# A change to a kernel

A Trainium2 kernel in Tile. Each change is traced through the code before it is run; then its result is given, and at the end why.

## The inputs

From the reference program:

~~~python
D_MODEL = 1024
BATCH = 1
SEQ = 512
DEPTH = 1
CHUNK = 64
EPS = 1e-6
RWKV_HEAD = 64
RWKV_HEADS = 8
RWKV_WIDTH = RWKV_HEADS * RWKV_HEAD
DECAY_LORA = 64
ICLR_LORA = 64
GATE_LORA = 128
GN_EPS = 64e-5
MLSTM_HEADS = 4
MLSTM_DK = 64
MLSTM_DV = 128
MLSTM_QK = MLSTM_HEADS * MLSTM_DK
MLSTM_WIDTH = MLSTM_HEADS * MLSTM_DV
CONV_WIDTH = 4
GATE_SOFTCAP = 15.0
MIX_WIDTH = RWKV_WIDTH + MLSTM_WIDTH
RWKV_COLS = 3 * RWKV_WIDTH + DECAY_LORA + ICLR_LORA + GATE_LORA
MLSTM_COLS = 2 * MLSTM_QK + 2 * MLSTM_WIDTH + 2 * MLSTM_HEADS
IN_COLS = RWKV_COLS + MLSTM_COLS
N_GROUPS = 4
EXPERTS_PER_GROUP = 8
N_EXPERTS = N_GROUPS * EXPERTS_PER_GROUP
TOP_K = 2
D_EXPERT = 256
D_CONV = D_MODEL
CONV_WIDTH_2 = 31
SSM_EXPAND = 2
D_INNER = SSM_EXPAND * D_MODEL
HEAD_DIM = 64
N_SSM_HEADS = D_INNER // HEAD_DIM
D_STATE = 128
SSM_CONV_WIDTH = 4
D_XBC = D_INNER + 2 * N_GROUPS * D_STATE
D_FF = ((8 * D_MODEL // 3 + 255) // 256) * 256
NORM_EPS = 1e-6
LN_EPS = 1e-5
def setup_inputs(seed=0):
    out = dict(first_inputs(seed))
    for name, value in second_inputs(seed + 1).items():
        if name != "x":
            out[name + "_2"] = value
    return out
def setup_inputs(seed=0):
    import zlib
    import numpy as np
    out = dict(_drawn_inputs(seed))
    spreads = {}
    factors = {'ada_b': 4.462,
     'mix_norm_w': 7.935,
     'rwkv_w_up': 22.04,
     'rwkv_k_k': 200.0,
     'rwkv_k_a': 4.494,
     'rwkv_gn_w': 64.0,
     'rwkv_gn_b': 200.0,
     'mlstm_conv_b': 200.0,
     'mlstm_i_b': 64.0,
     'mlstm_hn_w': 64.0,
     'ffn_norm_w': 31.816,
     'moe_b_group': 64.0,
     'moe_b_router': 64.0,
     'b_ada_mix_2': 5.571,
     'conv_dw_b_2': 8.0,
     'conv_ln_w_2': 3.976,
     'conv_ln_b_2': 35.732,
     'ssm_conv_b_2': 8.0,
     'd_skip_2': 8.0,
     'ssm_norm_w_2': 3.068,
     'b_ada_ffn_2': 4.781,
     'rwkv_w0': 8.0,
     'mlstm_conv_w': 8.0,
     'mlstm_f_b': 8.0}
    for name, (base, spread) in spreads.items():
        noise = np.random.default_rng([zlib.crc32(name.encode()), seed]).standard_normal(out[name].shape)
        drawn = base * np.exp(spread * noise) if base else spread * noise
        out[name] = __import__('jax').numpy.asarray(drawn.astype(out[name].dtype))
    for name, factor in factors.items():
        out[name] = (out[name] * factor).astype(out[name].dtype)
    return out
~~~

## The kernel

This version passes the check below. Parts that the changes do not touch are left out, as marked.

~~~python
import math
from contextlib import ExitStack, contextmanager
import concourse.bass as bass
import concourse.tile as tile
from concourse import mybir
from concourse._compat import with_exitstack
F32 = mybir.dt.float32
F32R = mybir.dt.float32r
I32 = mybir.dt.int32
AF = mybir.ActivationFunctionType
ALU = mybir.AluOpType
AX = mybir.AxisListType
PSUM = bass.MemoryType.PSUM
DRAM = bass.MemoryType.DRAM
# ... lines 15 to 17 left out
class Kern:
    def __init__(self, ctx, tc, a):
        self.ctx, self.tc, self.nc, self.a = ctx, tc, tc.nc, a
        self.pc = self.pg = ctx.enter_context(tc.tile_pool(name="const", bufs=1))
# ... lines 22 to 24 left out
        self.ps = ctx.enter_context(tc.tile_pool(name="psum", bufs=1, space=PSUM))
        self.pd = ctx.enter_context(tc.tile_pool(name="dram", bufs=1, space=DRAM))
        self.cols, self.rows = {}, {}
# ... lines 28 to 32 left out
    def stage(self, name, **nb):
        with self.tc.tile_pool(name=name, bufs=1, reuse_waits="tile") as pool:
# ... lines 35 to 39 left out
    def right(self, name):
        with self.tc.tile_pool(name=name, bufs=1, side="right", reuse_waits="tile") as pool:
# ... lines 42 to 62 left out
    def u(self, shape=(128, 512), dt=F32, name="u"):
        return self.pb.tile(list(shape), dt, name=name, tag="u2", bufs=self.nb["u2"])
    def v4(self, shape, dt=F32, name="v"):
        return self.pb.tile(list(shape), dt, name=name, tag="v4", bufs=self.nb["v4"])
    def half(self, shape, dt=F32, name="half"):
        return self.pr.tile(list(shape), dt, name=name, tag="h8", bufs=1)
    def r(self, shape, dt=F32, name="r", bufs=1):
        return self.pb.tile(list(shape), dt, name=name, tag="r_" + name, bufs=bufs)
    def big(self, shape=(128, 8, 512), dt=F32, name="big"):
        return self.pg.tile(list(shape), dt, name=name, tag="big", bufs=2)
    def keep(self, shape, dt=F32, name="keep"):
        self.uid += 1
        return self.pg.tile(list(shape), dt, name="%s_%d" % (name, self.uid))
    def mm(self, shape=(128, 512), name="mm"):
        return self.ps.tile(list(shape), F32, name=name, tag="mm", bufs=3)
    def pt(self, shape=(128, 512), name="pt"):
        return self.ps.tile(list(shape), F32, name=name, tag="pt", bufs=5)
# ... lines 80 to 84 left out
    def fetch(self, d):
        t = self.u(name="fetch")
        self.nc.gpsimd.dma_start(t, d)
        return t
    def consts(self):
        nc, pc = self.nc, self.pc
# ... lines 91 to 93 left out
        self.ident = pc.tile([128, 128], F32, name="ident")
        g.affine_select(self.ident, self.ones, pattern=[[1, 128]], base=0, channel_multiplier=-1,
                        compare_op=ALU.is_equal, fill=0.0)
        self.eps = pc.tile([128, 1], F32, name="eps")
        g.memset(self.eps, 1e-6)
        self.mhalf = pc.tile([128, 16], F32, name="mhalf")
        g.memset(self.mhalf, -0.5)
    def sheet(self, items, pool, q=None):
# ... lines 102 to 116 left out
        for t, rows, parts in groups:
# ... lines 118 to 122 left out
            for name, d0, a0, n, r in parts:
                for i in range(n):
                    self.cols[name, d0 + i] = c[:, a0 + i:a0 + i + 1]
                if n == r:
                    self.cols[name] = c[:, a0:a0 + n]
    DEEP = dict(wraw=8, whi=5, wlo=5)
    def wload(self, w, n0, width, k0=0, nk=NK, deep=False):
        m = nk * width
        if deep:
            get = lambda t, dt: self.pm.tile([128, 1024], dt, name="m" + t, tag="m" + t, bufs=self.DEEP[t])
# ... lines 133 to 138 left out
    def wcut(self, block):
        raw, get, m, width = block
        hi, lo = get("whi", F32R), get("wlo", F32R)
        self.nc.scalar.activation(hi[:, :m], raw[:, :m], AF.Copy)
        self.nc.vector.tensor_tensor(lo[:, :m], raw[:, :m], hi[:, :m].bitcast(F32), op=ALU.subtract)
# ... lines 144 to 160 left out
    def split(self, hi, lo, src):
        self.nc.scalar.activation(hi, src, AF.Copy)
        self.nc.vector.tensor_tensor(lo, src, hi.bitcast(F32), op=ALU.subtract)
# ... lines 164 to 172 left out
    def silu_c(self, name):
        t = self.keep([128, 8], name="silu")
        self.nc.scalar.activation(t, self.cols[name], AF.Silu)
# ... lines 176 to 178 left out
        V = nc.vector
# ... lines 180 to 191 left out
    def ada_cols(self, cs, w, n0, bias, name, scale_by=None):
        nc = self.nc
        c = self.cols[name] = self.keep([128, 8], name="ada")
# ... lines 195 to 199 left out
        nc.vector.tensor_tensor(c, p, bias, op=ALU.add)
        if scale_by is not None:
            nc.vector.scalar_tensor_tensor(c, c, 1.0, scale_by, op0=ALU.add, op1=ALU.mult)
        yield
    def ada_now(self, cs, w, n0, bias, name, k0, kn, scale_by=None):
        nc = self.nc
        Te = nc.tensor
        if k0 == 0:
            self.cols[name] = self.keep([128, 8], name="ada")
        c, width = self.cols[name], kn * 128
        p = self.mm([1, width], name="adar")
# ... lines 211 to 219 left out
        nc.scalar.activation(r, p, AF.Copy)
        yield
        pc = self.pt([128, kn], name="adap")
        for j in range(kn):
            Te.matmul(pc[:, j:j + 1], r[:, j * 128:(j + 1) * 128], self.ones[0:1, 0:1], start=True, stop=True)
        s = slice(k0, k0 + kn)
        nc.vector.tensor_tensor(c[:, s], pc, bias[:, s], op=ALU.add)
        if scale_by is not None:
            nc.vector.scalar_tensor_tensor(c[:, s], c[:, s], 1.0, scale_by[:, s], op0=ALU.add, op1=ALU.mult)
        yield
    def ada_row(self, cs, w, n0, b, name, scale_by=None):
# ... lines 231 to 233 left out
        dst = self.pd.tile([1, 1024], F32, name="row_" + name)
        for h in range(2):
# ... lines 236 to 242 left out
            if scale_by is not None:
# ... lines 244 to 247 left out
        self.rows[name] = dst
        yield
    def row(self, name):
        r = self.v4([128, 1024], name="row")
        self.nc.gpsimd.dma_start(r, self.rows[name].to_broadcast([128, 1024]))
        return r
    def rstd(self, xs):
        nc = self.nc
        st = self.pb.tile([128, 4], F32, name="rstd", tag="stat", bufs=8)
        for j in range(2):
            junk = self.u(name="junk")
            nc.scalar.activation(junk, xs[j], AF.Square, accum_out=st[:, j:j + 1])
        nc.vector.tensor_tensor(st[:, 2:3], st[:, 0:1], st[:, 1:2], op=ALU.add)
        nc.vector.tensor_scalar(st[:, 2:3], st[:, 2:3], 1.0 / 1024, 1e-6, op0=ALU.mult, op1=ALU.add)
        nc.gpsimd.tensor_tensor(st[:, 3:4], st[:, 2:3], self.mhalf[:, 0:1], op=ALU.pow)
        return st[:, 3:4]
    def to_features(self, xs):
        out = []
        for k in range(NK):
            p = self.pt(name="xtp")
            for t in range(NT):
                self.nc.tensor.transpose(p[:, t * 128:(t + 1) * 128],
                                         xs[t][k // 4][:, (k % 4) * 128:(k % 4 + 1) * 128], self.ident)
# ... lines 271 to 273 left out
            else:
                self.nc.scalar.activation(h, p, AF.Copy)
            out.append(h)
        return out
    def modulate(self, xT, R, scale, shift, keep=False):
        hi, lo = self.big(dt=F32R, name="hhi"), self.big(dt=F32R, name="hlo")
        self.modulate_part(hi, lo, range(NK), xT, R, scale, shift, keep)
        return hi, lo
    def modulate_part(self, hi, lo, ks, xT, R, scale, shift, keep=False):
        nc = self.nc
        for k in ks:
            src, s, b = xT[k], scale[:, k:k + 1], shift[:, k:k + 1]
            x = self.u(name="xm") if keep else src
            nc.vector.scalar_tensor_tensor(x, src, s, R, op0=ALU.mult, op1=ALU.mult)
            nc.scalar.activation(hi[:, k], x, AF.Identity, bias=b)
            nc.vector.scalar_tensor_tensor(lo[:, k], x, b, hi[:, k].bitcast(F32), op0=ALU.add, op1=ALU.subtract)
    def spread(self, col4):
        p = self.pt(name="spread")
        for t in range(NT):
            self.nc.tensor.matmul(p[:, t * 128:(t + 1) * 128], col4[:, t:t + 1].to_broadcast([128, 128]), self.ident,
                                  start=True, stop=True)
        return p
    def residual(self, xsrc, w, y, gate, dst=None, nk=NK, features=True, dstT=None, logits=None, mul=None, back=False,
                 each=None):
        nc = self.nc
        Te = nc.tensor
# ... lines 300 to 302 left out
        for j in range(4):
            c0 = j * 256
            ps = [self.mm([128, 2, 256], name="pres") for _ in range(2)]
            ks = list(range(0, nk, 4))
            for n, k0 in enumerate(reversed(ks) if back else ks):
                kn = min(4, nk - k0)
                hi, lo = self.wblock(w, c0, 256, k0, kn)
                for t in range(NT):
                    s = slice(t * 128, (t + 1) * 128)
                    for k in range(kn):
                        xh, xl = y[0][k0 + k][:, s], y[1][k0 + k][:, s]
                        first = n == 0 and k == 0 and t % 2 == 0
                        last = n == len(ks) - 1 and k == kn - 1
                        o = ps[t // 2][:, t % 2]
                        Te.matmul(o, xh, hi[:, k], start=first, stop=False, skip_group_check=True)
                        Te.matmul(o, xl, hi[:, k], start=False, stop=False, skip_group_check=True)
                        Te.matmul(o, xh, lo[:, k], start=False, stop=last, skip_group_check=True)
                self.pump(2)
                if each is not None:
# ... lines 322 to 324 left out
            for i in range(2):
# ... lines 326 to 328 left out
                nc.vector.tensor_tensor(y_, ps[i], g, op=ALU.mult)
                nc.vector.tensor_tensor(x, x, y_, op=ALU.add)
                for t in range(2):
                    nc.scalar.activation(y_[:, t], x[:, t], AF.Square, accum_out=ss[:, j, 2 * i + t:2 * i + t + 1])
                if dst is not None:
# ... lines 334 to 336 left out
            for k in range(2 * j, 2 * j + 2):
# ... lines 338 to 340 left out
                for t in range(NT):
                    Te.transpose(p[:, t * 128:(t + 1) * 128],
                                 row[t // 2][:, t % 2, (k % 2) * 128:(k % 2 + 1) * 128], self.ident)
# ... lines 344 to 346 left out
                else:
                    nc.scalar.activation(h, p, AF.Copy)
                xT.append(h)
                if dstT is not None:
                    nc.gpsimd.dma_start(dstT[k], h)
                if logits is not None:
# ... lines 353 to 356 left out
            if mul is not None and j < 3:
# ... lines 358 to 361 left out
        nc.gpsimd.tensor_tensor(ss[:, 5], ss[:, 4], self.mhalf[:, 0:4], op=ALU.pow)
        return pieces, ss[:, 5], xT
    def log1pexp(self, out, z, sign):
        V, A = self.nc.vector, self.nc.scalar
        sh = [128, z.shape[1], z.shape[2]]
# ... lines 367 to 369 left out
        A.activation(e, e, AF.Exp, scale=-1.0)
        V.tensor_scalar(w, e, 2.0, None, op0=ALU.add)
        V.reciprocal(w, w)
        V.tensor_tensor(w, w, e, op=ALU.mult)
        V.tensor_tensor(w2, w, w, op=ALU.mult)
        cs = [2.0 / (2 * k + 1) for k in range(9)]
        V.tensor_scalar(p, w2, cs[8], cs[7], op0=ALU.mult, op1=ALU.add)
# ... lines 377 to 379 left out
        V.tensor_tensor(p, p, w, op=ALU.mult)
        if sign > 0:
            V.scalar_tensor_tensor(out, z, 0.0, p, op0=ALU.max, op1=ALU.add)
        else:
            V.scalar_tensor_tensor(out, z, 0.0, p, op0=ALU.min, op1=ALU.subtract)
def vec(ap):
    return ap.rearrange("o (r c) -> (o r) c", c=128)
def taps(ap):
    return ap.rearrange("o j (r c) -> (o j r) c", c=128)
class RWKV:
    HEADS = (slice(0, 64), slice(64, 128))
    PACE = 1
    def __init__(self, K, h, w_in):
        self.K, self.h, self.w = K, h, w_in
# ... lines 394 to 404 stand in the diff
            g.memset(self.mhead[q, q.start:q.stop], 1.0)
        self.mlow = P("rw_low", 64)
# ... lines 407 to 414 stand in the diff
        self.om = P("rw_om", 14)
        nc.vector.tensor_scalar(self.om, K.cols["mu"], -1.0, 1.0, op0=ALU.mult, op1=ALU.add)
        self.oka = P("rw_oka", 4)
        nc.vector.tensor_scalar(self.oka, K.cols["k_a"], -1.0, 1.0, op0=ALU.mult, op1=ALU.add)
        self.pick8 = pc.tile([128, 4, 8], F32, name="rw_pick8")
        g.memset(self.pick8, 1.0 / 64)
        for h, q in enumerate(self.HEADS):
            g.affine_select(self.pick8[q], self.pick8[q], pattern=[[2, 4], [-1, 8]], base=h, channel_multiplier=0,
                            compare_op=ALU.is_equal, fill=0.0)
        self.l8 = P("rw_l8", 1)
        g.memset(self.l8, 8.0 * math.log(2.0))
        self.pcs = pc.tile([128, 4, 8], F32, name="rw_pc")
        self.lora = [K.u(name="lora") for _ in range(2)]
        for j, n in enumerate(("rwkv_w_up", "rwkv_a_up")):
            g.memset(self.lora[j], 0.0)
            nc.sync.dma_start(self.lora[j][j * 64:j * 64 + 64], K.a[n][0])
    def shifted(self, i, name, out=None):
        K, nc = self.K, self.K.nc
        wb = K.wblock(self.w, i * 128, 128)
        p = K.mm(name="pin")
        K.proj_f(p, wb, 0, 128, self.h)
        u = K.u([128, 8, 64], name=name) if out is None else out
        p3 = p.rearrange("p (c t) -> p c t", t=64)
        mu = K.cols["mu"][:, i:i + 1]
        nc.scalar.activation(u, p3, AF.Copy, scale=self.om[:, i:i + 1])
# ... lines 440 to 443 left out
    def project(self):
        K, nc = self.K, self.K.nc
        V, A, Te = nc.vector, nc.scalar, nc.tensor
# ... lines 447 to 450 left out
        for p in range(4):
            for j, (lst, b) in enumerate(((sg, "w0"), (al, "a0"))):
                ps = K.pt(name="plora")
                Te.matmul(ps, self.lora[j][:, p * 128:(p + 1) * 128], t, start=True, stop=True)
                o = K.u(name="sg")
                A.activation(o, ps, AF.Sigmoid, bias=K.cols[b][:, p:p + 1])
# ... lines 457 to 461 left out
        for p in range(4):
            uk = flat(self.shifted(4 + p, "uk"))
            sq = K.u(name="sq")
            A.activation(sq, uk, AF.Square, scale=K.cols["k_k"][:, p:p + 1])
            ps = K.pt(name="pn2")
            Te.matmul(ps, self.mhead, sq, start=True, stop=True)
            V.tensor_scalar(sq, ps, 1e-24, None, op0=ALU.max)
            uks.append(uk)
            rns.append(sq)
        for p in range(4):
            A.activation(rns[p], rns[p], AF.Ln, scale=65536.0)
        self.q5, self.bv = [], []
        c3 = lambda x: x.rearrange("p (c t) -> p c t", t=64)
        for p in range(4):
            c1 = lambda n: K.cols[n][:, p:p + 1]
            q5 = K.pr.tile([128, 8, 5, 64], F32, name="q5", tag="q5", bufs=4)
            uk, kk = uks[p], rns[p]
            A.activation(kk, kk, AF.Exp, scale=-0.5, bias=self.l8)
# ... lines 480 to 482 left out
            Pt = K.pr.tile([128, 8, 65], F32, name="P", tag="Ppad", bufs=2)
            nc.gpsimd.memset(Pt[:, :, 0:1], 1.0)
            A.activation(Pt[:, :, 1:65], c3(L), AF.Exp, scale=-DECAY)
            iP = K.u(name="iP")
            A.activation(iP, L, AF.Exp, scale=DECAY)
# ... lines 488 to 500 left out
            Te.matmul(pb, self.mhead, k2, start=True, stop=True)
# ... lines 502 to 506 left out
    def pair(self, out, lhsT, rhs, start=True, stop=True):
        for s in self.HEADS:
            self.K.nc.tensor.matmul(out[s], lhsT[s], rhs[s], start=start, stop=stop)
    def solve(self):
        K, nc = self.K, self.K.nc
        V, A_, g = nc.vector, nc.scalar, nc.gpsimd
        self.AT = AT = K.half([128, 32, 64], name="AT")
        for p in range(4):
            for hf in range(2):
                ps = K.pt([128, 4, 64], name="pA")
                m = p * 8 + hf * 4
                for i in range(4):
                    q5 = self.q5[p][:, hf * 4 + i]
                    self.pair(ps[:, i], q5[:, 2], q5[:, 1])
                A_.activation(AT[:, m:m + 4], ps, AF.Copy)
            yield
        A = K.v4([128, 32, 32], name="Amat")
# ... lines 524 to 531 left out
        for s in range(31):
# ... lines 533 to 535 left out
            V.tensor_tensor(T[:, s + 1:, :s + 1], T[:, s + 1:, :s + 1], tmp[:, :n, :s + 1], op=ALU.subtract)
            yield
    def join(self):
        K, nc = self.K, self.K.nc
        V, g = nc.vector, nc.gpsimd
        AT, T, qs = self.AT, self.T, self.qs
        DD = K.big([128, 2, 32, 64], name="DD")
        Dm, DT = DD[:, 0], DD[:, 1]
        self.TT = TT = K.big([128, 32, 128], name="TT")
        for z in (Dm, DT, TT):
            g.memset(z, 0.0)
        yield
        for q, f in qs:
            V.transpose(DT[q, :, f].rearrange("p m t -> p t m"), T[q])
            V.transpose(Dm[q, :, f].rearrange("p m t -> p t m"), T[q].rearrange("p t s -> p s t"))
            yield
        low = self.mlow[:, None, :].to_broadcast([128, 8, 64])
        for p in range(4):
            m = slice(p * 8, p * 8 + 8)
            ps = K.pt([128, 8, 64], name="pX")
            for c in range(8):
                self.pair(ps[:, c], AT[:, p * 8 + c], Dm[:, p * 8 + c])
            X = K.u([128, 8, 64], name="X")
            V.tensor_tensor(X, ps, low, op=ALU.mult)
            yield
            pT = K.pt([128, 8, 64], name="pTT")
            for c in range(8):
                self.pair(pT[:, c], X[:, c], DT[:, p * 8 + c])
            for q in self.HEADS:
                V.tensor_tensor(TT[q, m, q], DT[q, m], pT[q], op=ALU.subtract)
            yield
    def scan(self):
        K, nc = self.K, self.K.nc
        V, A, Te, g = nc.vector, nc.scalar, nc.tensor, nc.gpsimd
        tile = lambda n, w=128, b=4: K.pr.tile([128, w], F32, name=n, tag="rw_" + n, bufs=b)
        self.Y = [K.u(name="yr") for _ in range(4)]
        NX = 4
        x4s, bts = [], []
        for i in range(NX):
            x4 = K.u([128, 4, 128], name="x4")
            bt = K.pr.tile([128, 128], F32, name="rw_bt%d" % i)
            for q in self.HEADS:
# ... lines 578 to 584 left out
        def prep(n):
# ... lines 586 to 592 left out
            for i, x in enumerate((b, kx, vx)):
                Te.transpose(g1[:, i * 128:(i + 1) * 128], x, K.ident)
            s1 = tile("s1", 384, 5)
            A.activation(s1, g1, AF.Copy)
# ... lines 597 to 600 left out
            MT = tile("MT", 128, 5)
            V.tensor_tensor(MT.rearrange("p (a b) -> p a b", a=2), g2[:, 0:2],
                            self.incl[:, None, :].to_broadcast([128, 2, 64]), op=ALU.mult)
            for q in self.HEADS:
                V.tensor_tensor(BT[q, q], g2[q, 2], self.strict[q], op=ALU.mult)
            units[n] = [s1, MT, al, BT, None, None, None]
        def first(n):
            c, p = divmod(n, 4)
            s1, MT, al, BT = units[n][:4]
            q1 = K.mm([128, 512], name="pq1")
# ... lines 611 to 615 left out
            A.activation(R1, o, AF.Copy)
            units[n][4:6] = [q1, R1]
        def second(n):
# ... lines 619 to 622 left out
            SA = tile("SA")
            A.activation(SA, o, AF.Copy, scale=-1.0)
            units[n][6] = SA
        def third(n):
            c, p = divmod(n, 4)
            s1, MT, _, _, q1, _, SA = units.pop(n)
# ... lines 629 to 638 left out
            if c < 7:
                Sn = tile("St", 128, 6)
                pcc = self.pcs[:, p, c:c + 1]
                if c:
                    StP = tile("StP", 128, 3)
                    A.activation(StP, St[p], AF.Copy, scale=pcc)
# ... lines 645 to 648 left out
            V.tensor_copy(self.Y[p][:, c * 64:(c + 1) * 64], qy)
# ... lines 650 to 666 left out
        for _ in self.finish(1):
            pass
    def finish(self, half):
        K, nc = self.K, self.K.nc
        V, A, Te = nc.vector, nc.scalar, nc.tensor
        c = slice(half * 256, half * 256 + 256)
        if half == 0:
            self.gup = K.u(name="gup")
            nc.gpsimd.dma_start(self.gup, K.a["rwkv_g_up"][0])
            self.gd = K.fetch(self.gd)
            self.bv = [K.fetch(b) for b in self.bv]
            yield
        sqs = []
# ... lines 680 to 687 stand in the diff
            A.activation(sq, y, AF.Square)
            sqs.append(sq)
            yield
        pv = K.pt([8, 256], name="pvar")
        for p in range(4):
            Te.matmul(pv, self.pick8[:, p], sqs[p], start=(p == 0), stop=(p == 3))
        vr = K.u([8, 256], name="vrow")
        V.tensor_copy(vr, pv)
        yield
        pvt = K.pt([128, 2, 8], name="pvt")
        for t in range(2):
            Te.transpose(pvt[:, t], vr[:, t * 128:(t + 1) * 128], K.ident[0:8, 0:8])
        rs = K.u([128, 2, 2, 8], name="rs")
        V.tensor_scalar(rs[:, 0], pvt, 64e-5, None, op0=ALU.add)
        nc.gpsimd.tensor_tensor(rs[:, 1].rearrange("p t h -> p (t h)"), rs[:, 0].rearrange("p t h -> p (t h)"),
                                K.mhalf, op=ALU.pow)
        wide = []
        for t in range(2):
            w = K.u([128, 8, 64], name="rsw")
            A.activation(w, rs[:, 1, t, :, None].to_broadcast([128, 8, 64]), AF.Copy)
            wide.append(w.rearrange("p h j -> p (h j)"))
        yield
        for p in range(4):
            y = self.Y[p][:, c]
            pr = K.pt([128, 2, 128], name="prs")
            for t in range(2):
                Te.matmul(pr[:, t], wide[t][:, p * 128:(p + 1) * 128], K.ident, start=True, stop=True)
            V.tensor_tensor(y, y, pr.rearrange("p t c -> p (t c)"), op=ALU.mult)
            V.tensor_scalar(y, y, K.cols["gn_w"][:, p:p + 1], K.cols["gn_b"][:, p:p + 1], op0=ALU.mult, op1=ALU.add)
            V.tensor_tensor(y, y, self.bv[p][:, c], op=ALU.add)
            pg = K.pt([128, 256], name="pgate")
            Te.matmul(pg, self.gup[:, p * 128:(p + 1) * 128], self.gd[:, c], start=True, stop=True)
            V.tensor_tensor(y, y, pg, op=ALU.mult)
            yield
class MLSTM:
# ... lines 723 to 732 stand in the diff
                        compare_op=ALU.is_ge, fill=-30000.0)
        self.gb = pc.tile([128, 8], F32, name="ml_gb")
        for j, n in enumerate(("mlstm_i_b", "mlstm_f_b")):
            nc.sync.dma_start(self.gb[:, j * 4:j * 4 + 4], K.a[n].to_broadcast([128, 4]))
    def proj(self, c0, width=128):
        K = self.K
        wb = K.wblock(self.w, 1792 + c0, width)
        p = K.mm(name="pin")
        K.proj_f(p[0:width], wb, 0, width, self.h)
        K.pump(3, 1)
        return p
    def project(self):
        K, nc = self.K, self.K.nc
        V, A, Te = nc.vector, nc.scalar, nc.tensor
# ... lines 747 to 749 left out
        gt = K.pc.tile([128, 4, 8], F32, name="gt")
        pT = K.pt([128, 4, 8], name="pgt")
        for t in range(4):
            Te.transpose(pT[:, t], gf[:, t * 128:(t + 1) * 128], K.ident[0:8, 0:8])
        V.tensor_tensor(gt, pT, self.gb[:, None, :].to_broadcast([128, 4, 8]), op=ALU.add)
        A.activation(gt, gt, AF.Tanh, scale=1.0 / 15)
        V.tensor_scalar(gt, gt, 15.0, None, op0=ALU.mult)
        K.log1pexp(gt[:, :, 4:8], gt[:, :, 4:8], sign=-1.0)
        self.gates = []
        for j in range(2):
            pj = K.pt([4, 512], name="prow")
            for t in range(4):
                Te.transpose(pj[:, t * 128:(t + 1) * 128], gt[:, t, j * 4:j * 4 + 4], K.ident)
            gj = K.u([4, 512], name="grow")
            V.tensor_copy(gj, pj)
            self.gates.append(gj)
        self.decays()
        self.qk = []
        for i in range(4):
            p = self.proj(i * 128)
            acc = K.u(name="qk")
            w = lambda j: K.cols["cw"][:, j * 4 + i:j * 4 + i + 1]
            A.activation(acc, p, AF.Identity, scale=w(3), bias=K.cols["cb"][:, i:i + 1])
            for j in range(3):
                d = 3 - j
# ... lines 775 to 781 stand in the diff
                hi, lo = K.wblock(self.w, 2304 + j * 256, 256, kh * 4, 4)
                for t in range(4):
                    s = slice(t * 128, (t + 1) * 128)
                    o = ps[t // 2][:, t % 2]
                    for k in range(4):
                        xh, xl = self.h[0][:, kh * 4 + k, s], self.h[1][:, kh * 4 + k, s]
                        Te.matmul(o, xh, hi[:, k], start=(kh == 0 and k == 0 and t % 2 == 0), stop=False,
                                  skip_group_check=True)
                        Te.matmul(o, xl, hi[:, k], start=False, stop=False, skip_group_check=True)
# ... lines 791 to 797 stand in the diff
            A.activation(o, self.proj(1024 + i * 128), AF.Sigmoid)
            self.o.append(K.spill(o))
    def decays(self):
        K, nc = self.K, self.K.nc
        V, Te = nc.vector, nc.tensor
        li, lf = self.gates
        row = lambda n: K.u([4, 512], name=n)
        m, cb, r0, r13, r2 = (row(n) for n in ("m", "cb", "R0", "R13", "R2"))
        rows = [r0, r13[:, 0:384], r2[:, 0:256], r13[:, 384:512]]
        V.tensor_tensor_scan(m, lf, li, 0.0, op0=ALU.add, op1=ALU.max)
        one = K.ones[0:4, 0:1]
        for s in range(4):
            n = 512 - 128 * s
            V.tensor_tensor_scan(rows[s], one.to_broadcast([4, n]), lf[:, s * 128:], 0.0, op0=ALU.mult, op1=ALU.add)
# ... lines 812 to 883 stand in the diff
    K.sheet([("c", vec(a["c"])), ("c2", vec(a["c_2"])), ("ada_b", vec(a["ada_b"])), ("nw", vec(a["mix_norm_w"]))], K.pg, nc.sync)
    cs, cs2 = K.silu_c("c"), K.silu_c("c2")
    K.cs2 = cs2
    ada_w, ada_b = a["ada_w"][0], K.cols["ada_b"]
    part = lambda j: ada_b[:, j * 8:(j + 1) * 8]
    xs = []
    for t in range(NT):
        xs.append([K.u(name="x") for _ in range(2)])
        for j in range(2):
            nc.sync.dma_start(xs[t][j], a["x"][0, t * 128:(t + 1) * 128, j * 512:(j + 1) * 512])
    rs = K.keep([128, 4], name="rs0")
    for t in range(NT):
        V.tensor_copy(rs[:, t:t + 1], K.rstd(xs[t]))
    xT = K.to_features(xs)
    R = K.spread(rs)
    h = K.big(dt=F32R, name="hhi"), K.big(dt=F32R, name="hlo")
    kn = 2
    for k0 in range(0, 8, kn):
        gens = [K.ada_now(cs, ada_w, 1024, part(1), "scale_m", k0, kn, K.cols["nw"]),
                K.ada_now(cs, ada_w, 0, part(0), "shift_m", k0, kn)]
        for _ in range(2):
            for g in gens:
                next(g)
        K.modulate_part(*h, range(k0, k0 + kn), xT, R, K.cols["scale_m"], K.cols["shift_m"])
    K.sheet([
# ... lines 909 to 911 left out
        ("gn_w", vec(a["rwkv_gn_w"])), ("gn_b", vec(a["rwkv_gn_b"])), ("hn_w", vec(a["mlstm_hn_w"])),
        ("cb", vec(a["mlstm_conv_b"])), ("cw", taps(a["mlstm_conv_w"])),
    ], K.pc)
# ... lines 915 to 922 left out
    K.later(K.ada_cols(cs2, w2, 1024, K.cols["b2"][:, 8:16], "scale_m2", K.cols["nw2"]))
    K.later(K.ada_cols(cs2, w2, 0, K.cols["b2"][:, 0:8], "shift_m2"))
    K.later(K.ada_row(cs2, w2, 2048, a["b_ada_mix_2"][0:1, 2048:3072], "gate_m2"))
    with K.right("rwkv") as K.pr:
# ... lines 927 to 933 left out
        Y = {}
        K.later(rw.join(), 1)
        ml.mix(Y)
# ... lines 937 to 940 left out
        for p in range(4):
            Y[p] = rw.Y[p]
        for k in range(7, -1, -1):
            K.split(yhi[:, k], ylo[:, k], Y[k])
        K.drain()
    his, los = ([y[:, k] for k in range(8)] for y in (yhi, ylo))
    x1 = [K.pd.tile([128, 512], F32, name="x1_%d" % k) for k in range(NK)]
    moe = MoE(K, x1)
    K.pm = K.late.enter_context(K.right("moe_weights"))
# ... lines 950 to 953 left out
    pieces, rstd, _ = K.residual(a["x"][0], a["w_out"][0], (his, los), gate, dstT=x1, logits=(pl, moe.wr), mul=scr,
# ... lines 955 to 958 left out
class MoE:
    CAP = 64
    def __init__(self, K, x1):
        self.K, self.x1 = K, x1
        self.ahead = []
    def router(self):
        K, nc, a = self.K, self.K.nc, self.K.a
        V, G, Te = nc.vector, nc.gpsimd, nc.tensor
        self.rev = K.keep([128, 32], name="rev")
        G.iota(self.rev, pattern=[[-1, 32]], base=32, channel_multiplier=0, allow_small_or_imprecise_dtypes=True)
        self.io = K.keep([128, 64], name="io64")
        G.iota(self.io, pattern=[[1, 64]], base=1, channel_multiplier=0, allow_small_or_imprecise_dtypes=True)
        self.e64 = K.keep([128, 32], name="e64")
        G.iota(self.e64, pattern=[[self.CAP, 32]], base=0, channel_multiplier=0, allow_small_or_imprecise_dtypes=True)
        self.before = K.pc.tile([128, 128], F32, name="before")
        G.affine_select(self.before, K.ones, pattern=[[1, 128]], base=0, channel_multiplier=-1,
                        compare_op=ALU.is_gt, fill=0.0)
        K.sheet([("scale_f", vec(K.rows["scale_f"])), ("shift_f", vec(K.rows["shift_f"]))], K.pc)
# ... lines 977 to 979 left out
        br = K.pc.tile([128, 36], F32, name="br")
# ... lines 981 to 983 left out
        for k in range(8):
            Te.matmul(p, K.cols["shift_f"][:, k:k + 1].to_broadcast([128, 128]), wr[:, k], start=(k == 0), stop=(k == 7))
        self.lc = K.pc.tile([128, 36], F32, name="lconst")
        V.tensor_tensor(self.lc, p, br, op=ALU.add)
        V.tensor_tensor(wr, wr, K.cols["scale_f"][:, :, None].to_broadcast([128, 8, 36]), op=ALU.mult)
    def first_max(self, vals, n, name):
        K, V = self.K, self.K.nc.vector
# ... lines 991 to 994 left out
        V.tensor_tensor(eq, vals, mx.to_broadcast(sh), op=ALU.is_equal)
        rev = self.rev[:, None, 32 - n:].to_broadcast(sh)
        V.tensor_tensor(eq, eq, rev, op=ALU.mult)
# ... lines 998 to 1000 left out
        V.tensor_tensor(oh, rev, t.to_broadcast(sh), op=ALU.is_equal)
        return oh, mx
    def take(self, pieces, rstd, pl, scr, shr):
        K, nc = self.K, self.K.nc
        V, A, G, Te = nc.vector, nc.scalar, nc.gpsimd, nc.tensor
# ... lines 1006 to 1028 left out
    def route(self, lg):
        K, nc = self.K, self.K.nc
        V, A, Te = nc.vector, nc.scalar, nc.tensor
# ... lines 1032 to 1036 left out
        sel = K.r([128, 4, 8], name="sel")
        V.tensor_reduce(sel, t4.rearrange("p t g j -> p t j g"), axis=AX.X, op=ALU.add)
        o1, m1 = self.first_max(sel, 8, "o1")
        sel2 = K.r([128, 4, 8], name="sel2")
        V.scalar_tensor_tensor(sel2, o1, -1e30, sel, op0=ALU.mult, op1=ALU.add)
# ... lines 1042 to 1048 left out
        V.tensor_tensor(M, O[0], O[1], op=ALU.add)
        self.later = (gl, gm, m1, m2, O)
        return M
    def rank(self, M):
        K, nc = self.K, self.K.nc
        V, Te = nc.vector, nc.tensor
        pr = K.pt([128, 5, 32], name="prank")
        flat = lambda x: x.rearrange("p t e -> p (t e)")
        Te.matmul(flat(pr[:, 0:4]), self.before, flat(M), start=True, stop=False, skip_group_check=True)
        for n in range(3, -1, -1):
            Te.matmul(flat(pr[:, 4 - n:5]), K.ones, flat(M[:, 0:n + 1]), start=False, stop=(n == 0),
                      skip_group_check=True)
        self.rm = K.keep([128, 4, 32], name="rankm")
        V.scalar_tensor_tensor(self.rm, pr[:, 0:4], 1.0, M, op0=ALU.add, op1=ALU.mult)
        self.pr = pr
    def weigh(self):
        K, nc = self.K, self.K.nc
        V, A = nc.vector, nc.scalar
        gl, gm, m1, m2, O = self.later
        rank = K.r([128, 5, 32], name="rank")
        V.tensor_copy(rank, self.pr)
# ... lines 1070 to 1074 left out
        ex = K.r([128, 4, 4], name="ex")
        V.tensor_tensor(ex, gl, gm.to_broadcast([128, 4, 4]), op=ALU.subtract)
        A.activation(ex, ex, AF.Exp)
        gw = K.r([128, 4, 1], name="gw")
        V.tensor_reduce(gw[:, :, 0], ex, axis=AX.X, op=ALU.add)
# ... lines 1080 to 1082 left out
        V.tensor_tensor(e, m2, m1, op=ALU.subtract)
        A.activation(e, e, AF.Exp)
        w1 = K.r([128, 4, 1], name="w1")
        V.tensor_scalar(w1, e, 1.0, None, op0=ALU.add)
# ... lines 1087 to 1090 left out
        V.tensor_scalar(fits, rank, float(self.CAP), None, op0=ALU.is_lt)
        slot = K.r([128, 4, 32], name="slot")
        V.tensor_tensor(slot, rank, self.e64[:, None, :].to_broadcast([128, 4, 32]), op=ALU.add)
        V.tensor_tensor(slot, slot, fits, op=ALU.mult)
# ... lines 1095 to 1115 left out
    def onehot(self, g):
        K = self.K
        oh = K.pm.tile([128, 4, 4, 64], F32R, name="oh", tag="oh", bufs=1)
        self.ohi = K.nc.vector.tensor_tensor(oh, self.io[:, None, None, :].to_broadcast([128, 4, 4, 64]),
                                             self.rm[:, :, 4 * g:4 * g + 4, None].to_broadcast([128, 4, 4, 64]),
                                             op=ALU.is_equal).ins
        return oh
    def gather(self, g):
        K, nc = self.K, self.K.nc
        V, A, Te = nc.vector, nc.scalar, nc.tensor
        oh = self.oh
        xs = K.pb.tile([128, 8, 4, 2, 64], F32R, name="xs", tag="xs", bufs=2)
        for part, src in enumerate((self.hhi, self.hlo)):
            for k2 in range(4):
# ... lines 1130 to 1135 left out
                A.activation(xs[:, k2 * 2:k2 * 2 + 2, :, part], p, AF.Copy)
# ... lines 1137 to 1174 left out
    def experts(self):
        K, nc, a = self.K, self.K.nc, self.K.a
        V, A, G, Te = nc.vector, nc.scalar, nc.gpsimd, nc.tensor
# ... lines 1178 to 1187 left out
        for e in range(32):
# ... lines 1189 to 1223 left out
            def tail(e=e, ah=ah, al=al, wds=wds):
                yo = K.v4([64, 1024], name="yo")
                for j in range(2):
                    pd = K.mm([64, 512], name="pdn")
# ... lines 1228 to 1237 left out
    def overflow(self):
        K, nc, a = self.K, self.K.nc, self.K.a
        V, A, Te = nc.vector, nc.scalar, nc.tensor
# ... lines 1241 to 1243 left out
        with K.tc.If(most > self.CAP):
# ... lines 1245 to 1255 left out
            for e in range(32):
                act = []
                R = K.spread(self.over[:, :, e])
                for f in range(2):
                    ps = []
# ... lines 1261 to 1279 left out
    def combine(self, x3):
        K, nc = self.K, self.K.nc
        V, A, G, Te = nc.vector, nc.scalar, nc.gpsimd, nc.tensor
# ... lines 1283 to 1298 left out
        sq = None
        for t in range(NT):
# ... lines 1301 to 1313 left out
            sq = K.v4([128, 8, 128], name="sq")
# ... lines 1315 to 1318 left out
        rows = K.u([2, 512], name="srow")
# ... lines 1320 to 1346 left out
class Mixer2:
    def __init__(self, K, xsrc, h):
        self.K, self.x, self.h = K, xsrc, h
        a, nc, pc, g = K.a, K.nc, K.pc, K.nc.gpsimd
# ... lines 1351 to 1357 left out
        g.affine_select(self.tri, K.ones, pattern=[[1, 128]], base=0, channel_multiplier=-1,
                        compare_op=ALU.is_ge, fill=0.0)
        self.mean = pc.tile([128, 128], F32, name="mean1024")
# ... lines 1361 to 1372 left out
        K = self.K
# ... lines 1374 to 1378 left out
        K, nc = self.K, self.K.nc
# ... lines 1380 to 1394 left out
        K, nc = self.K, self.K.nc
        V, A = nc.vector, nc.scalar
# ... lines 1397 to 1418 left out
        V, G = self.K.nc.vector, self.K.nc.gpsimd
# ... lines 1420 to 1422 left out
    def conv_norm(self):
        K, nc = self.K, self.K.nc
        V, A, Te = nc.vector, nc.scalar, nc.tensor
        self.his, self.los = [], []
        pm = K.pt(name="pmean")
        Te.matmul(pm, self.mean, self.sum, start=True, stop=True)
        ss = self.sum
        for i in range(8):
# ... lines 1431 to 1433 left out
            else:
                sq = K.u(name="sq")
# ... lines 1436 to 1439 left out
        rs = K.spread(self.rsqrt4(self.rg[:, 4], self.col_sums(ss), 1024, 1e-5))
# ... lines 1441 to 1451 left out
        K, nc = self.K, self.K.nc
        V, A = nc.vector, nc.scalar
# ... lines 1454 to 1480 left out
        K, nc = self.K, self.K.nc
        V, A = nc.vector, nc.scalar
# ... lines 1483 to 1485 left out
        A.activation(c, p, AF.Identity, scale=w(3), bias=K.cols["sb"][:, i:i + 1])
# ... lines 1487 to 1491 left out
        K = self.K
# ... lines 1493 to 1507 left out
    def steps(self):
        K, nc = self.K, self.K.nc
        V, A, Te = nc.vector, nc.scalar, nc.tensor
# ... lines 1511 to 1519 left out
        sm = lambda n: K.pc.tile([128, 4, 32], F32, name=n)
        self.dt, da, self.acs, self.wd, self.et = sm("ss_dt"), sm("ss_da"), sm("ss_acs"), sm("ss_wd"), sm("ss_et")
        V.tensor_tensor(self.dt, pT, self.dtb[:, None, :].to_broadcast([128, 4, 32]), op=ALU.add)
        K.log1pexp(self.dt, self.dt, sign=1.0)
# ... lines 1524 to 1544 left out
    def ssd(self, g, tiles):
        K, nc = self.K, self.K.nc
        V, A, Te = nc.vector, nc.scalar, nc.tensor
# ... lines 1548 to 1557 left out
        pcb = K.pt([128, 4, 128], name="pcb")
        for c in range(4):
            Te.matmul(pcb[:, c], ch(B, c), ch(C, c), start=True, stop=True)
        cb = K.u([128, 4, 128], name="cbm")
        V.tensor_tensor(cb, pcb, self.tri[:, None, :].to_broadcast([128, 4, 128]), op=ALU.mult)
        Es, eas = [], []
        def decays(i):
# ... lines 1565 to 1572 left out
            for hh in range(2):
                for c in range(4):
                    h = 2 * i + hh
                    A.activation(E[:, hh, c], E[:, hh, c], AF.Relu, scale=-1.0,
                                 bias=self.acs[:, c, 8 * g + h:8 * g + h + 1])
# ... lines 1578 to 1607 left out
        for i in range(4):
# ... lines 1609 to 1611 left out
            pd, po = K.pt(name="pyd"), K.pt(name="pyo")
# ... lines 1613 to 1633 left out
        rs = K.spread(self.rsqrt4(self.rg[:, g], self.col_sums(ss), 512, 1e-6))
# ... lines 1635 to 1641 left out
        K, nc, a = self.K, self.K.nc, self.K.a
        V, A, Te = nc.vector, nc.scalar, nc.tensor
# ... lines 1644 to 1670 left out
def second_mixer(K, x3, h):
# ... lines 1672 to 1690 left out
    _, rstd, xT = K.residual(x3, a["w_out_2"][0], (mh, ml), gate, x4)
    return x4, K.modulate(xT, K.spread(rstd), K.cols["scale_f2"], K.cols["shift_f2"])
def second_ffn(K, x4, h, dst):
    a, nc = K.a, K.nc
    V, A = nc.vector, nc.scalar
# ... lines 1696 to 1700 left out
    for i in range(22):
        ps = []
# ... lines 1703 to 1709 left out
        V.tensor_tensor(s, s, ps[1], op=ALU.mult)
# ... lines 1711 to 1714 left out
    pieces, rstd, _ = K.residual(x4, a["w_ffn_down_2"][0], (his, los), gate, None, nk=22, features=False)
# ... lines 1716 to 1725 left out
    K = Kern(ctx, tc, a)
# ... lines 1727 to 1745 left out
_OUTS = [((1, 512, 1024), "float32")]
def kernel(**inputs):
# ... lines 1748 to 1759 left out
    shape, dtype = _OUTS[0]
# ... lines 1761 to 1765 left out
~~~

## The check

Each version is built for the chip and then run in the instruction-level simulator with its race detector on. The run must end, and the outputs must be finite and agree with the reference within bounds. A version can fail by a data race, a semaphore race, a deadlock, NaN or inf, wrong values, a read of memory that it has not written, or a refusal by the build. The simulator fills memory that was never written with NaN and refuses most reads of bytes that still belong to an earlier tile. Tile gives a tile its slot at its first write; tiles of one tag take their slots in the order in which the code first writes them, while other ready work may be reordered; a deadlock over slots is found when the kernel is built. The race detector takes semaphore waits and drains, with what follows from them, as order. Queue order serves between TensorE's matmuls and transposes, except in the row-tile case below; on another engine it does not order a compute instruction's write after an earlier compute instruction's read, whatever the distance. It also counts as data races, when nothing orders them, two engines on one PSUM bank and 32-partition quadrant, reads included; two matmuls from different row tiles of one tiling mode into one bank and quadrant; and two Pool instructions in which different Q7 cores both read or both write the same 16 partitions, the cores being counted from each operand's start partition. A wait on an engine's compute instruction covers its earlier compute instructions. Most reads of SBUF or PSUM bytes last written under another tensor's name are refused, padding included.

## Change 1, to the kernel above

~~~diff
--- before.py
+++ after.py
@@ -394,11 +394,11 @@
         nc, pc = K.nc, K.pr
         g = nc.gpsimd
         P = lambda n, w=128: pc.tile([128, w], F32, name=n)
-        self.strict, self.incl = P("rw_strict", 64), P("rw_incl", 64)
-        for m, op in ((self.strict, ALU.is_gt), (self.incl, ALU.is_ge)):
-            g.memset(m, 1.0)
-            for q in self.HEADS:
-                g.affine_select(m[q], m[q], pattern=[[1, 64]], base=0, channel_multiplier=-1, compare_op=op, fill=0.0)
+        m = P("rw_causal", 65)
+        self.strict, self.incl = m[:, 0:64], m[:, 1:65]
+        g.memset(m, 1.0)
+        for q in self.HEADS:
+            g.affine_select(m[q], m[q], pattern=[[1, 65]], base=0, channel_multiplier=-1, compare_op=ALU.is_gt, fill=0.0)
         self.mhead = P("rw_head")
         g.memset(self.mhead, 0.0)
         for q in self.HEADS:
@@ -407,8 +407,6 @@
         g.memset(self.mlow, 0.0)
         for q in self.HEADS:
             g.memset(self.mlow[q.start + 32:q.stop, 0:32], 1.0)
-        self.mean = P("rw_mean")
-        g.tensor_scalar(self.mean, self.mhead, 1.0 / 64, 0.0, op0=ALU.mult, op1=ALU.add)
         self.rst = P("rw_rst", 512)
         g.memset(self.rst, 1.0)
         g.memset(self.rst.rearrange("p (c t) -> p c t", t=64)[:, :, 0:1], 0.0)
@@ -680,8 +678,8 @@
         for p in range(4):
             y = self.Y[p][:, c]
             pm = K.pt([128, 256], name="pmean")
-            Te.matmul(pm, self.mean, y, start=True, stop=True)
-            V.tensor_tensor(y, y, pm, op=ALU.subtract)
+            Te.matmul(pm, self.mhead, y, start=True, stop=True)
+            V.scalar_tensor_tensor(y, pm, -1.0 / 64, y, op0=ALU.mult, op1=ALU.add)
             if p % 2 == 0:
                 sq2 = K.u([128, 2, 256], name="sq")
             sq = sq2[:, p % 2]
@@ -723,10 +721,6 @@
     def __init__(self, K, h, w_in):
         self.K, self.h, self.w = K, h, w_in
         nc, pc, g = K.nc, K.pc, K.nc.gpsimd
-        self.pick = pc.tile([128, 4, 4], F32, name="ml_pick")
-        g.memset(self.pick, 1.0)
-        g.affine_select(self.pick, self.pick, pattern=[[1, 4], [-1, 4]], base=0, channel_multiplier=0,
-                        compare_op=ALU.is_equal, fill=0.0)
         self.neg = pc.tile([128, 128], F32, name="ml_neg")
         g.memset(self.neg, 0.0)
         g.affine_select(self.neg, self.neg, pattern=[[1, 128]], base=0, channel_multiplier=-1,
@@ -775,7 +769,9 @@
                 V.scalar_tensor_tensor(acc[:, d:], p[:, 0:512 - d], w(j), acc[:, d:], op0=ALU.mult, op1=ALU.add)
             A.activation(acc, acc, AF.Silu)
             self.qk.append(acc)
-        self.v = [K.u(name="mv") for _ in range(4)]
+        self.v = [K.u([128, 4, 129], name="mv") for _ in range(4)]
+        for v in self.v:
+            nc.gpsimd.memset(v[:, :, 128:129], 1.0)
         for j in range(2):
             ps = [K.mm([128, 2, 256], name="pv") for _ in range(2)]
             for kh in range(2):
@@ -791,7 +787,8 @@
                         Te.matmul(o, xh, lo[:, k], start=False, stop=(kh == 1 and k == 3), skip_group_check=True)
                 K.pump(3, 1)
             for t in range(4):
-                A.activation(self.v[t][:, j * 256:(j + 1) * 256], ps[t // 2][:, t % 2], AF.Copy)
+                A.activation(self.v[t][:, 2 * j:2 * j + 2, 0:128],
+                             ps[t // 2][:, t % 2].rearrange("p (h d) -> p h d", d=128), AF.Copy)
         self.o = []
         for i in range(4):
             o = K.u(name="mo")
@@ -812,72 +809,76 @@
             b = slice(s * 128, s * 128 + 128)
             V.tensor_tensor(cb[:, b], li[:, b], rows[s][:, 0:128], op=ALU.subtract)
             V.tensor_tensor(rows[s], rows[s], m[:, s * 128:], op=ALU.subtract)
-        pcb = K.pt([128, 4, 4], name="pcb")
+        pcb = K.pt([128, 2, 4, 4], name="pcb")
         for t in range(4):
-            Te.transpose(pcb[:, t], cb[:, t * 128:(t + 1) * 128], K.ident[0:4, 0:4])
-        colb = K.pc.tile([128, 4, 4], F32, name="ml_colb")
-        V.tensor_copy(colb, pcb)
-        self.m, self.rows, self.colb = m, rows, colb
+            for j, x in enumerate((cb, m)):
+                Te.transpose(pcb[:, j, t], x[:, t * 128:(t + 1) * 128], K.ident[0:4, 0:4])
+        cols = K.pc.tile([128, 3, 4, 4], F32, name="ml_cols")
+        self.colb, self.em = cols[:, 0], cols[:, 2]
+        V.tensor_copy(cols[:, 0:2], pcb)
+        nc.scalar.activation(self.em, cols[:, 1], AF.Exp, scale=-2.0)
+        self.rows = []
+        for n, x, w in (("r0", r0, 512), ("r13", r13, 512), ("r2", r2, 256)):
+            d = K.pd.tile([4, w], F32, name="ml_" + n)
+            nc.gpsimd.dma_start(d, x[:, 0:w])
+            self.rows.append(d)
     def mix(self, Y):
         K, nc = self.K, self.K.nc
         V, A, Te = nc.vector, nc.scalar, nc.tensor
-        m, rows, colb = self.m, self.rows, self.colb
-        li, lf = self.gates
-        pden = K.pt([4, 512], name="pden")
-        nums = []
+        colb = self.colb
+        sm = K.pc.tile([128, 3, 4, 4], F32, name="ml_sm")
+        den, ms, r = sm[:, 0], sm[:, 1], sm[:, 2]
+        def join(h, num):
+            p = K.pt([128, 512], name="pnT")
+            for t in range(4):
+                Te.transpose(p[:, t * 128:(t + 1) * 128], num[:, t], K.ident)
+            o = K.fetch(self.o[h])
+            V.scalar_tensor_tensor(o, p, K.cols["hn_w"][:, h:h + 1], o, op0=ALU.mult, op1=ALU.mult)
+            Y[4 + h] = o
+        last = None
         for h in range(4):
             r0_ = (h % 2) * 64
             q, k = self.qk[h // 2], self.qk[2 + h // 2]
-            sel = K.ident[0:4, h:h + 1].to_broadcast([4, 128])
-            sts = []
+            R = []
+            for d in self.rows:
+                w = d.shape[1]
+                e = K.u([128, w], name="ex")
+                nc.sync.dma_start(e, d[h:h + 1, :].to_broadcast([128, w]))
+                R.append(e)
+            sts = [R[0], R[1][:, 0:384], R[2], R[1][:, 384:512]]
             for s in range(4):
                 n = 512 - 128 * s
-                pe = K.pt(name="pexp")
-                Te.matmul(pe[:, :n], sel, rows[s], start=True, stop=False)
-                Te.matmul(pe[:, 0:128], K.ident, self.neg, start=False, stop=True)
-                ex = K.u(name="ex")
-                A.activation(ex[:, :n], pe[:, :n], AF.Exp, bias=colb[:, s, h:h + 1])
+                ex, cb = sts[s], colb[:, s, h:h + 1]
+                V.scalar_tensor_tensor(ex[:, 0:128], ex[:, 0:128], cb, self.neg, op0=ALU.add, op1=ALU.min)
+                A.activation(ex[:, 0:128], ex[:, 0:128], AF.Exp)
+                if n > 128:
+                    A.activation(ex[:, 128:], ex[:, 128:], AF.Exp, bias=cb)
                 pS = K.pt(name="pS")
                 Te.matmul(pS[:, :n], k[r0_:r0_ + 64, s * 128:(s + 1) * 128], q[r0_:r0_ + 64, s * 128:],
                           start=True, stop=True)
-                V.scalar_tensor_tensor(ex[:, :n], pS[:, :n], 0.125, ex[:, :n], op0=ALU.mult, op1=ALU.mult)
-                sts.append(ex[:, :n])
+                V.scalar_tensor_tensor(ex, pS[:, :n], 0.125, ex, op0=ALU.mult, op1=ALU.mult)
                 K.pump(1, 1)
-            pn = K.mm(name="pnum")
-            for s in range(4):
-                Te.matmul(pn[:, s * 128:], self.v[s][:, h * 128:(h + 1) * 128], sts[s],
-                          start=(s == 0), stop=(s == 3))
-                Te.matmul(pden[:, s * 128:], self.pick[:, h], sts[s], start=(h == 0 and s == 0),
-                          stop=(h == 3 and s == 3))
-            num = K.u(name="num")
-            A.activation(num, pn, AF.Copy)
-            nums.append(num)
-        em, ms = li, lf
-        A.activation(em, m, AF.Exp, scale=-2.0)
-        A.activation(ms, pden, AF.Square)
-        V.tensor_tensor(em, ms, em, op=ALU.max)
-        pms = K.pt([4, 512], name="pms")
-        for h in range(4):
-            sq = K.u(name="sq")
-            A.activation(sq, nums[h], AF.Square)
-            Te.matmul(pms, self.pick[:, h], sq, start=(h == 0), stop=(h == 3))
-        V.tensor_scalar(ms, pms, 1.0 / 128, None, op0=ALU.mult)
-        V.scalar_tensor_tensor(ms, em, 1e-6, ms, op0=ALU.mult, op1=ALU.add)
-        pmt = K.pt([128, 4, 4], name="pmt")
-        for t in range(4):
-            Te.transpose(pmt[:, t], ms[:, t * 128:(t + 1) * 128], K.ident[0:4, 0:4])
-        rs = K.pc.tile([128, 2, 16], F32, name="ml_rs")
-        V.tensor_copy(rs[:, 0], pmt.rearrange("p a b -> p (a b)"))
-        nc.gpsimd.tensor_tensor(rs[:, 1], rs[:, 0], K.mhalf, op=ALU.pow)
-        for h in range(4):
-            pr = K.pt(name="pbc")
+            if last is not None:
+                join(*last)
+            pn = [K.mm([128, 2, 129], name="pnum") for _ in range(2)]
             for t in range(4):
-                Te.matmul(pr[:, t * 128:(t + 1) * 128], rs[:, 1, t * 4 + h:t * 4 + h + 1].to_broadcast([128, 128]),
-                          K.ident, start=True, stop=True)
-            y, o = nums[h], K.fetch(self.o[h])
-            V.tensor_tensor(y, y, pr, op=ALU.mult)
-            V.scalar_tensor_tensor(o, y, K.cols["hn_w"][:, h:h + 1], o, op0=ALU.mult, op1=ALU.mult)
-            Y[4 + h] = o
+                for s in range(t + 1):
+                    Te.matmul(pn[t // 2][:, t % 2], sts[s][:, (t - s) * 128:(t - s + 1) * 128], self.v[s][:, h],
+                              start=(s == 0), stop=(s == t))
+            num = K.u([128, 4, 128], name="num")
+            for t in range(4):
+                A.activation(num[:, t], pn[t // 2][:, t % 2, 0:128], AF.Square, accum_out=ms[:, h, t:t + 1])
+            for i in range(2):
+                V.tensor_copy(den[:, h, 2 * i:2 * i + 2], pn[i][:, :, 128])
+            V.tensor_tensor(den[:, h], den[:, h], den[:, h], op=ALU.mult)
+            V.tensor_tensor(den[:, h], den[:, h], self.em[:, :, h], op=ALU.max)
+            V.tensor_scalar(ms[:, h], ms[:, h], 1.0 / 128, None, op0=ALU.mult)
+            V.scalar_tensor_tensor(ms[:, h], den[:, h], 1e-6, ms[:, h], op0=ALU.mult, op1=ALU.add)
+            nc.gpsimd.tensor_tensor(r[:, h], ms[:, h], K.mhalf[:, 0:4], op=ALU.pow)
+            for t in range(4):
+                A.activation(num[:, t], pn[t // 2][:, t % 2, 0:128], AF.Copy, scale=r[:, h, t:t + 1])
+            last = h, num
+        join(*last)
 def first_mixer(K):
     nc, a = K.nc, K.a
     V, A, Te = nc.vector, nc.scalar, nc.tensor
~~~

### Trace

1. Hunks in order.
- `rw_causal` [128,65] replaces `rw_strict` and `rw_incl`; views `m[:, 0:64]`, `m[:, 1:65]`.
- `rw_mean` removed.
- `finish`: matmul with `mhead`, factor -1/64 moved to VectorE.
- `ml_pick` removed.
- `mv` tiles (tag `u2`) become [128,4,129], column 128 memset to 1.
- Copies into `v` go per head.
- `decays`: `pcb` [128,2,4,4], `ml_cols`, `em` in token layout, rows spilled to DRAM.
- `mix`: rows reloaded by broadcast, mask by `min`, `pnum` [128,2,129] (tag `mm`), `ml_sm`, delayed `join`.

2. Causal masks. `is_gt` on j - p keeps m[p,j] = 1 for j > p. `strict[p,j] = m[p,j]` is j > p. `incl[p,j] = m[p,j+1]` is j+1 > p, so j >= p. Both equal the old masks, per head slice. The memset covers all 65 columns before the selects. The two selects work on partitions 0-63 and 64-127, which are disjoint.

3. Group-norm mean. `mhead` is 1 on the diagonal blocks, so `pm` is the head sum and `pm * (-1/64) + y` is y minus the mean. One input lies in PSUM and one in SBUF, which is legal: the Trainium skill, page "PSUM — Partial Sum Buffer", allows VectorE at most one tensor input from PSUM. `self.mean` in `Mixer2` is a separate attribute. `pick` has no reader left in the new `mix`.

4. Size of `mv`. 4 x 129 x 4 = 2064 bytes per partition, against 2048 for [128,512]. Slots of a tag in one pool take the largest tile, so every `u2` slot of the pool that holds `mv` grows, to 2080 bytes if padded to 32. The count `nb["u2"]` is in lines left out, so no total can be formed; growth is about 32 bytes a slot, offset in part by the removed 512-byte `rw_mean`.

5. Writes to `v`. `ps[t // 2][:, t % 2]` holds 256 value columns for j, i.e. heads 2j and 2j+1. The copy puts them in `v[t][:, 2j:2j+2, 0:128]`; j = 0, 1 cover heads 0-3. The memset writes column 128 of all four heads. Every byte of `v[s][:, h]` (129 columns) is written under the name `mv` before `mix`. The memset targets SBUF, legal for GpSimd. It becomes the first write of the four tiles, after the last `acc` write in program order, and it precedes `mo`.

6. `decays`. `pcb` is 32 fp32 columns, one bank; eight transposes write disjoint 4-column pieces and nothing accumulates. `cols[:, 0:2]` takes all of it, so `cols[:,1][p,t,h]` is m of head h at token t*128+p, and `em = exp(-2m)`. The scan gives m = max(lf + m_prev, li), with li above -15 after the softcap, so em is at most exp(30): finite. Are the spilled bytes all written? `r0` 512 columns by `rows[0]`; `r13` 0:384 by `rows[1]` and 384:512 by `rows[3]`; `r2` 0:256 by `rows[2]`, and the DMA reads `x[:, 0:256]` only. The loads in `mix` read the same DRAM pool tiles, so Tile places the wait on the store.

7. The mask changes from add to min. Old: exponent = rows + neg + cb. New: min(rows + cb, neg), with `neg[p,j]` = 0 for j >= p and -30000 below. Is rows + cb always at most 0 where j >= p? rows[s][t] = (sum of lf from s*128 to t) - m_t and cb = li_k - (sum of lf from s*128 to k). The total is li_k + sum of lf over k+1..t - m_t, and the scan makes m_t at least that quantity. The clamp at 0 removes only rounding. For j < p, min gives at most -30000 and Exp gives 0. Off-diagonal blocks have all tokens after all keys, and `Exp` with `bias=cb` is bounded by 1. Shapes: `sts` widths are 512, 384, 256, 128, equal to n for s = 0..3; at s = 3, n = 128 and the second Exp is skipped. Both SBUF inputs and `cb` start at partition 0.

8. `pnum` accumulation. Each tile is 258 x 4 = 1032 bytes, one bank, holding two groups. Matmul order for a head: t=0: s=0 (start, stop) into `pn[0][:,0]`; t=1: s=0 (start), s=1 into `pn[0][:,1]`; t=2: s=0..2 into `pn[1][:,0]`; t=3: s=0..3 into `pn[1][:,1]`. Does the start of t=1 damage t=0? The same PSUM page states that a start clears the bits of the bank but leaves the data; t=0 gets no later matmul, and likewise t=2 is finished before t=3 starts. Matmuls complete in program order per the Trainium skill, page "TensorE: Matmul & The Clock Gate". Index check: for t=3, s=1, `sts[1][:, 256:384]` holds tokens 128+256..128+384, chunk 3; for s=3, columns 0:128. The stationary operand has keys on partitions, so the output is [token,129]; column 128 is the sum over keys, the old `pden`. All operands are fp32 and the output is 129 columns, under 512.

9. Row tiles. `pS` uses K=64 from partition 0 or 64, but each `pS` tile takes one matmul in its own bank, and a reused `pt` slot waits for the VectorE read of the earlier tile. The `pnum` matmuls all use full 128 rows.

10. Readers of `pn`. ScalarE Square, VectorE copy of column 128 and ScalarE Copy touch the same tile; Tile serialises same-bank pairs of two engines within a tensor. The final Copy also waits on `r[:, h]`, which descends from the VectorE copy. `ms[:, h, t]` is written by `accum_out` for t = 0..3 and `den[:, h, 0:4]` by i = 0, 1. `em[:, :, h]` is indexed [token,t], matching `den[:, h]`. The formula sum(num²)/128 + 1e-6·max(den², em), then power -0.5, is the old one. The pow instructions for different h use full partitions from 0, so each core keeps its own 16.

11. `join`. `num[:, t]` is [token,dv]; the transposes give `p` [dv,512 tokens], times `hn_w[:, h]` per partition, times the gate `o`. `Y[4+h]` is set for h = 0..2 inside the loop and for h = 3 by the last call.

12. Slots. `mm` has 3 slots; `mix` holds 2 at once. Head h+1's second tile needs one of head h's, freed by Copy activations that come earlier in program order and depend on nothing later. The pumped `rw.join()` uses `pt`, not `mm`; which other generators `pump` may run between the `pn` creation and its use is moot, since no `pump` call lies there. `pt` loses the long-lived `pden`. For `u2`: the old peak held m, cb-free rows (3), li, lf, up to 4 `ex` and 4 nums; the new one holds 3 `ex`, 2 nums and up to 4 `o`, with m, rows and gates released after `decays`. The live count does not rise.

13. Weighing. No printed line yields a race, an unwritten read or a wrong value. The riskiest new access is the pair of groups per `pnum` bank, closed by the loop order `for t ... for s in range(t + 1)`, which ends each group before the next `start=(s == 0)`. The residual risk is SBUF space from the larger `u2` slot, which cannot be summed. The forecast is a pass.

Verdict before the run: it passes the check (chance of passing: 77 in 100).

### Result

The version passed the check.

## Why change 1 passed

A near version read memory that it had not written, or went out of bounds:

~~~text
RuntimeError: Attempt to read data for sbuf tensor R2_1307 (id: 208) accessed memory that's potentially conflicting with
  - iP_958 (line 64, id: 164)
~~~

From that version to this one:

~~~diff
--- before.py
+++ after.py
@@ -819,7 +819,7 @@
         nc.scalar.activation(self.em, cols[:, 1], AF.Exp, scale=-2.0)
         self.rows = []
-        for n, x in (("r0", r0), ("r13", r13), ("r2", r2)):
-            d = K.pd.tile([4, 512], F32, name="ml_" + n)
-            nc.gpsimd.dma_start(d, x)
+        for n, x, w in (("r0", r0, 512), ("r13", r13, 512), ("r2", r2, 256)):
+            d = K.pd.tile([4, w], F32, name="ml_" + n)
+            nc.gpsimd.dma_start(d, x[:, 0:w])
             self.rows.append(d)
     def mix(self, Y):
@@ -842,8 +842,9 @@
             R = []
             for d in self.rows:
-                e = K.u(name="ex")
-                nc.sync.dma_start(e, d[h:h + 1, :].to_broadcast([128, 512]))
+                w = d.shape[1]
+                e = K.u([128, w], name="ex")
+                nc.sync.dma_start(e, d[h:h + 1, :].to_broadcast([128, w]))
                 R.append(e)
-            sts = [R[0], R[1][:, 0:384], R[2][:, 0:256], R[1][:, 384:512]]
+            sts = [R[0], R[1][:, 0:384], R[2], R[1][:, 384:512]]
             for s in range(4):
                 n = 512 - 128 * s
~~~

The easiest place to break was the new spill of the decay rows to DRAM in `decays`. `R2` is allocated by `row = lambda n: K.u([4, 512], name=n)`, but its only writers, the scan and the subtract, go through `rows[2] = r2[:, 0:256]` (s = 2, n = 512 − 256 = 256). Columns 256:512 are never written under the name `R2`.

The near version ran `nc.gpsimd.dma_start(d, x)` over all 512 columns. The message names the reader's tensor, `R2_1307`, and the earlier owner of those bytes, `iP_958`, another `K.u` tile of tag `u2`. It does not name the instruction, but this DMA is the only printed read of `r2` past column 256. The rule is the checker's, shown by the message: most reads of bytes last written under another tensor's name are refused, this DMA's among them. `("r2", r2, 256)` with `x[:, 0:w]` keeps the read inside the written part; `r0` and `r13` (384 + 128) are fully written. The kernel before the change read only `rows[s]`.

The near version used just `R[2][:, 0:256]`, so the stale columns would likely not have reached an output on a chip (not run).

The other risk, two groups per `pnum` bank, is closed by `for s in range(t + 1)` inside `for t`: each group ends before the next `start=(s == 0)` clears the bank's bits.

The trace in hindsight. Step 6 decided it: it asked whether the spilled bytes were all written and closed on "the DMA reads `x[:, 0:256]` only". Step 8 closed the `pnum` banks.

Step 12 is right that "The live count does not rise", but its counts are too high on both sides. In the order of the code the old peak never held 4 `ex` with 4 nums, since the fourth `num` follows the last read of the `ex`, and the new one never holds 2 nums, since `join(*last)` reads the earlier one first. Its totals omit `qk` and `v`, four tiles each in both versions. Step 4 left the space open, because the value of `nb["u2"]` is not printed. The pass settles both the space for 2064-byte `u2` tiles and the slot counts.

To carry over. When a change adds a DMA that spills a pooled tile formerly used only through slices, add up the columns written under that tile's name and check that the DMA's source range stays inside them.
